# A change to a kernel

A Trainium2 kernel in raw Bass. Each change is traced through the code before it is run; then its result is given, and at the end why.

## The inputs

From the reference program:

~~~python
D_MODEL = 1024
BATCH = 1
SEQ = 512
DEPTH = 2
GLA_HEADS = 4
GLA_DK = 64
GLA_DV = 128
GLA_GATE_RANK = 16
GLA_GATE_TEMP = 16.0
GLA_CHUNK = 64
NSA_HEADS = 8
NSA_KV_GROUPS = 2
NSA_HPG = NSA_HEADS // NSA_KV_GROUPS
NSA_DH = 64
NSA_CMP_BLOCK = 32
NSA_CMP_STRIDE = 16
NSA_CMP_HIDDEN = 128
NSA_SEL_BLOCK = 64
NSA_TOPN = 16
NSA_WINDOW = 512
NSA_QBLOCK = 128
NSA_BRANCHES = 3
SGU_WIDTH = 2 * D_MODEL
SGU_GROUPS = 8
SGU_CHUNK = 128
FFN_HIDDEN = 4 * D_MODEL
NORM_EPS = 1e-6
NEG_BIG = -1e30
POS_BIG = 1e30
EVEN_PROJ_SIZES = (GLA_HEADS * GLA_DK, GLA_HEADS * GLA_DK, GLA_HEADS * GLA_DV, GLA_GATE_RANK, GLA_HEADS * GLA_DV, NSA_HEADS * NSA_DH, NSA_KV_GROUPS * NSA_DH, NSA_KV_GROUPS * NSA_DH, NSA_KV_GROUPS * NSA_DH, NSA_KV_GROUPS * NSA_DH, NSA_KV_GROUPS * NSA_DH, NSA_KV_GROUPS * NSA_DH, NSA_HEADS * NSA_BRANCHES)
EVEN_PROJ_WIDTH = sum(EVEN_PROJ_SIZES)
EVEN_MIX_WIDTH = GLA_HEADS * GLA_DV + NSA_HEADS * NSA_DH
DEPTH_2 = 1
GRID_W = 64
HEAD_DIM = 64
def setup_inputs(seed=0):
    out = dict(first_inputs(seed))
    for name, value in second_inputs(seed + 1).items():
        if name != "x":
            out[name + "_2"] = value
    return out
def setup_inputs(seed=0):
    import zlib
    import numpy as np
    out = dict(_drawn_inputs(seed))
    spreads = {}
    factors = {'nsa_gate_b': 4.689,
     'o_ln_g': 3.8,
     'o_ln_b': 22.564,
     'ln0_b_2': 2.8,
     'b_in_2': 8.0,
     'na_rpb_2': 42.814,
     'swa_sink_2': 64.0,
     'b_out_2': 3.355,
     'ln1_b_2': 2.782,
     'b_ff1_2': 6.871,
     'b_ff2_2': 3.332,
     'ln2_b_2': 2.795}
    for name, (base, spread) in spreads.items():
        noise = np.random.default_rng([zlib.crc32(name.encode()), seed]).standard_normal(out[name].shape)
        drawn = base * np.exp(spread * noise) if base else spread * noise
        out[name] = jnp.asarray(drawn.astype(out[name].dtype))
    for name, factor in factors.items():
        out[name] = (out[name] * factor).astype(out[name].dtype)
    return out
~~~

## The kernel

This version passes the check below. Parts that the changes do not touch are left out, as marked.

~~~python
from contextlib import ExitStack
import numpy as np
import concourse.bass as bass
from concourse import mybir
F32 = mybir.dt.float32
F32R = mybir.dt.float32r
BF16 = mybir.dt.bfloat16
ACT = mybir.ActivationFunctionType
ALU = mybir.AluOpType
AX = mybir.AxisListType
P = 128
T = 512
HT = T // 2
TB = T // P
D = 1024
KC = D // P
# ... lines 17 to 20 left out
HD = 64
# ... lines 22 to 31 left out
BASE, NP = {}, 0
# ... lines 33 to 35 left out
VEC, NV = {}, 0
# ... lines 37 to 39 left out
    VEC[_name] = NV
    NV += _n
CON, NC = {}, 0
# ... lines 43 to 63 left out
        _lo, _hi = max(0, _t - 1) * P, min(TB, _t + 2) * P
        PAIRS.append(("swa", _p, _t, _lo, _hi - _lo))
NU = len(PAIRS)
LAST_OF = {}
for _i, _u in enumerate(PAIRS):
# ... lines 69 to 74 stand in the diff
            i = n - first
            if name.startswith("ffn"):
                return "act" if i % 16 < 8 else "dve"
            if name == "sgu_in":
                return "gelu" if i < 16 else "dve"
# ... lines 80 to 83 left out
READS = {"act": [0], "dve": [0]}
for _n in range(NP):
    _r = panel_reader(_n)
    for _e in READS:
        READS[_e].append(READS[_e][-1] + (_r == _e))
NA_PAIRS = U_SWA - U_NA
BESIDE = set(range(BASE["mix2_in"] + 12, BASE["mix2_branch"]))
QUAD = (2, 3, 4, 5)
LED = ("ffn0", "ffn1", "mix2_in", "ffn2")
TAIL_AT = {"ffn0": 4, "sgu_out": 6, "ffn1": 7, "mix2_out": 9, "ffn2": 11}
NSA_FIRST, NSA_THEN = (7, 6, 4, 5), (2, 3, 0, 1)
BANK = []
# ... lines 96 to 130 left out
def build(nc, stream, x, vec, con, rope, cmp_pos, cmp_w1, cmp_w2, gate_w, w_s, b_s, rpb, mask, out, stop=None):
    with ExitStack() as ctx:
        sems = {}
        def sem(name):
            if name not in sems:
                sems[name] = ctx.enter_context(nc.semaphore(name))
            return sems[name]
# ... lines 138 to 153 left out
        spare = keep("spare", [P, T])
        rs = keep("rs", [P, T])
# ... lines 156 to 158 left out
        vecs = keep("vecs", [P, NV])
# ... lines 160 to 163 left out
        stat = keep("stat", [P, 16, 16])
# ... lines 165 to 167 left out
        def at(name, shape, kb, dt=F32):
            assert shared + int(kb * 1024) + int(np.prod(shape[1:])) * 4 <= nc.sbuf_usable_end, name
            return nc.alloc_sbuf_tensor_at(name, shape, dt, offset=shared + int(kb * 1024))
        xb = at("xb", [P, KC, 2, T], 0, F32R)
        acc = at("acc", [P, KC, T], 32)
# ... lines 173 to 178 stand in the diff
        g_v = at("g_v", [P, TB, T], 32)
        g_s = at("g_s", [P, 2 * TB, 2, P], 40)
        g_q = at("g_q", [P, 2, T], 48)
        g_k = at("g_k", [P, 2, T], 52)
        g_b = at("g_b", [P, 2, T], 56)
# ... lines 184 to 228 left out
        ps = [ctx.enter_context(nc.psum_tensor(f"ps{i}", [P, T], F32)) for i in range(8)]
        ident = cons[:, CON["ident"]:CON["ident"] + P]
        mean_w = cons[:, CON["mean"]:CON["mean"] + P]
        def col(table, i=0):
            return vecs[:, VEC[table] + i:VEC[table] + i + 1]
        def con_col(name):
            return cons[:, CON[name]:CON[name] + 1]
# ... lines 236 to 238 left out
        taken = {"act": sem("act_taken"), "dve": sem("dve_taken")}
        setup = sem("setup")
        def act_split(act, n, more=0, panels_more=0):
# ... lines 242 to 247 left out
            nc.scalar.activation(ring[:, m % RING, 0], raw[:, m % RING], ACT.Copy).then_inc(hi_done, 1)
        def dve_split(dve, n, more=0):
# ... lines 250 to 253 left out
            nc.vector.tensor_tensor(ring[:, m % RING, 1], raw[:, m % RING], ring[:, m % RING, 0].bitcast(F32),
                                    ALU.subtract).then_inc(lo_done, 1)
        def pe_free_bank(pe, bank, n, more=0):
            before = [m for m in range(max(0, n - 64), n) if bank in BANKS[m]]
            if before and panel_reader(before[-1]) != "gelu":
                r = panel_reader(before[-1])
                pe.wait_ge(taken[r], READS[r][before[-1] + 1] + more)
# ... lines 261 to 263 left out
        def pe_panel(pe, n, operand, ready=None, more=0, free_more=0, blocks=range(KC), bank=None, free=True,
# ... lines 265 to 268 left out
            bank = ps[BANK[n]] if bank is None else bank
            blocks = list(blocks)
            for i, k in enumerate(blocks):
                if ready is not None:
                    pe.wait_ge(ready[0], ready[1] + k + 1)
# ... lines 274 to 286 left out
        def act_item(act, i, dst, src):
            act.wait_ge(sem("xf_ready"), i + 1)
            nc.scalar.activation(dst[:, 0], src, ACT.Copy).then_inc(sem("xhi_ready"), 1)
        def pool_item(pool, i, dst, src):
            pool.wait_ge(sem("xhi_ready"), i + 1)
            nc.gpsimd.tensor_tensor(dst[:, 1], src, dst[:, 0].bitcast(F32), ALU.subtract).then_inc(sem("xlo_ready"), 1)
# ... lines 293 to 297 left out
        def half(s):
            return slice(HT * s, HT * s + HT)
        def act_square(act, i, k, src):
            if 8 * i + k >= 2:
                act.wait_ge(sem("sq_summed"), 8 * i + k - 1)
            nc.scalar.activation(sq[:, k % 2], src, ACT.Square).then_inc(sem("sq_ready"), 1)
        def pool_squares(pool, i):
            for k in range(1, KC - 1):
                pool.wait_ge(sem("sq_ready"), 8 * i + k + 1)
                pool.wait_ge(sem("sq_summed"), 8 * i + (k if k > 1 else 0))
                nc.gpsimd.tensor_tensor(part[:, :], sq[:, 0] if k == 1 else part[:, :], sq[:, k % 2], ALU.add)\
                    .then_inc(sem("sq_summed"), 2 if k == 1 else 1)
        def pe_squares(pe, i):
            pe.wait_ge(sem("sq_summed"), 8 * i + 7)
            nc.tensor.matmul(ps[7][:, :], mean_w, part[:, :], start=True, stop=False)
            pe.wait_ge(sem("sq_ready"), 8 * i + 8)
            nc.tensor.matmul(ps[7][:, :], mean_w, sq[:, 1], start=False, stop=True).then_inc(sem("sq_summed"), 1)
        STEPS = ([("rs", 0), ("step", 0), ("out", 0), ("step", 1), ("split", 0), ("step", 2), ("out", 1), ("step", 3),
                  ("out", 2), ("out", 3), ("split", 1), ("step", 4), ("step", 5), ("split", 2), ("step", 6), ("split", 3),
                  ("step", 7), ("last", 0)],
                 [("rs", 1)] + [("step", k) for k in range(7)] + [("split", 4), ("step", 7), ("last", 1), ("split", 5),
# ... lines 319 to 325 stand in the diff
                    n, bank = n0 + q, q // 2 + (0 if s else 4)
                    if s == 0:
# ... lines 328 to 334 stand in the diff
                                                  stop=(k == KC - 1 and w == 1))
                    if s == 1:
                        mm.then_inc(panel_done, 1)
                    elif q % 2 == 1:
                        mm.then_inc(sem("tail_a"), 1)
                    after(s, q)
        def pe_hold(pe, bank, count):
            for _ in range(count):
                nc.tensor.matmul(bank[:, :], ident, cons[:, CON["scan"]:CON["scan"] + HT], start=True, stop=True)
        HOLD = {"ffn0": (0, 3), "ffn1": (0, 3), "mix2_in": (7, 9), "ffn2": (3, 3)}
        def pe_quad(pe, name, ready, after):
            n0 = BASE[name]
            for s in range(2):
                for k in range(KC):
                    if s == 0 and k % 2 == 0:
                        pe.wait_ge(lo_done, n0 + k // 2 + 1)
                    if k == 0:
                        if s == 0:
                            pe_free(pe, n0 + 1)
                        pe_hold(pe, ps[QUAD[1]][:, half(s)], HOLD[name][s])
                    pe.wait_ge(*ready(s, k))
                    for c in range(4):
                        if s == 0 and k == 0:
                            pe_free(pe, n0 + c)
# ... lines 359 to 373 left out
        def tail_out(eng, name, s, p):
            n0, t0 = tail_base(name)
            if s == 0:
                eng.wait_ge(sem("tail_out"), t0 + p + 1)
            else:
                eng.wait_ge(taken["dve"], READS["dve"][n0 + 2 * p + 2])
        def dve_tail(dve, name, s, p, dst):
            n0, t0 = tail_base(name)
            if s == 0:
                dve.wait_ge(sem("tail_a"), t0 + p + 1)
            else:
                dve.wait_ge(panel_done, n0 + 2 * p + 2)
            src = ps[p if s else 4 + p][:, :].rearrange("p (c t) -> p c t", c=2)
            two = dst[:, 4 + 2 * p:6 + 2 * p, half(s)]
            ins = nc.vector.tensor_tensor(two, two, src, ALU.add)
            if s == 0:
                ins.then_inc(sem("tail_out"), 1)
            else:
                ins.then_inc(taken["dve"], 2)
        def act_post_full(act, r, k):
            nc.scalar.activation(xf[:, k], acc[:, k], ACT.Square).then_inc(sem("post_sq"), 1)
        def act_post_square(act, r, name, s, p):
# ... lines 396 to 398 left out
            nc.scalar.activation(xf[:, 2 * p:2 * p + 2, half(s)], acc[:, 4 + 2 * p:6 + 2 * p, half(s)], ACT.Square)\
                .then_inc(sem("post_sq"), 1)
        def pool_post_full(pool, r):
            pool.wait_ge(sem("base_ready"), 1 if r == 1 else 2)
            for k in range(4):
                pool.wait_ge(sem("post_sq"), 8 * r + k + 1)
                if k > 0:
                    pool.wait_ge(sem("post_part"), POST_PART[r] + k)
                nc.gpsimd.tensor_tensor(part[:, :], part[:, :], xf[:, k], ALU.add).then_inc(sem("post_part"), 1)
        def pool_post_half(pool, r, s, q):
            pool.wait_ge(sem("post_sq"), 8 * r + 4 + 2 * s + q // 2 + 1)
# ... lines 410 to 412 left out
        def pe_post(pe, r, s):
            if r == 0:
                pe.wait_ge(sem("post_part"), 5 * s + 5)
                nc.tensor.matmul(ps[6 + s][:, half(s)], mean_w, part[:, half(s)], start=True, stop=False)
                pe.wait_ge(sem("post_sq"), 4 * s + 4)
                nc.tensor.matmul(ps[6 + s][:, half(s)], mean_w, xf[:, 3, 0:HT], start=False, stop=False)
                mm = nc.tensor.matmul(ps[6 + s][:, half(s)], mean_w, xf[:, 3, HT:T], start=False, stop=True)
            else:
                pe.wait_ge(sem("post_part"), POST_PART[r] + (5 + s + 1 if r == 2 else 4 + 3 * s + 3))
                nc.tensor.matmul(ps[6 + s][:, half(s)], mean_w, part[:, half(s)], start=True, stop=False)
                pe.wait_ge(sem("post_sq"), 8 * r + (6 + s + 1 if r == 2 else 4 + 2 * s + 2))
                mm = nc.tensor.matmul(ps[6 + s][:, half(s)], mean_w, xf[:, 3, half(s)], start=False, stop=True)
            mm.then_inc(sem("post_summed"), 1)
        def act_post_sd(act, r, s):
            act.wait_ge(sem("post_summed"), 2 * r + s + 1)
            nc.scalar.activation(ps[6 + s][:, half(s)], ps[6 + s][:, half(s)], ACT.Sqrt,
                                 bias=con_col("eps6") if r in (0, 2) else 0.0).then_inc(sem("post_sd"), 1)
        def dve_post_rs(dve, chain, r, s):
            dve.wait_ge(sem("post_sd"), 2 * r + s + 1)
            chain(nc.vector.reciprocal(ps[6 + s][:, half(s)], ps[6 + s][:, half(s)]))
        def dve_post_scale(dve, r, s, k, g):
            nc.vector.scalar_tensor_tensor(out=acc[:, k, half(s)], in0=acc[:, k, half(s)], scalar=col("norm_g", g * KC + k),
                                           in1=ps[6 + s][:, half(s)], op0=ALU.mult, op1=ALU.mult).then_inc(sem("post_ready"), 1)
        def dve_post_add(dve, r, s, k):
            dve.wait_ge(sem("post_ready"), 16 * r + 8 * s + k + 1)
            nc.vector.tensor_tensor(h[:, k, half(s)], h[:, k, half(s)], acc[:, k, half(s)], ALU.add)\
                .then_inc(sem("h_ready"), 1)
# ... lines 440 to 464 left out
        def act_boundary(act, r, name, g_pre, square):
            def hi(s, k):
                act.wait_ge(sem("h_ready"), 16 * r + 8 * s + k + 1)
# ... lines 468 to 497 left out
        def pre_ready(name):
            return lambda s, k: (sem("pre_lo"), PRE_AT[name] + 8 * s + k + 1)
        def dve_pre_lo(dve, g, k):
            dve.wait_ge(sem("pre_hi"), k + 1)
            nc.vector.scalar_tensor_tensor(out=xa[:, k, 1], in0=h[:, k], scalar=col("norm_g", g * KC + k),
                                           in1=xa[:, k, 0].bitcast(F32), op0=ALU.mult, op1=ALU.subtract)\
# ... lines 504 to 508 left out
        def pe_pair(pe, n, ready):
# ... lines 510 to 512 left out
            for k in range(KC):
                pe.wait_ge(ready[0], ready[1] + k + 1)
# ... lines 515 to 529 left out
        def pool_mean_full(pool, m, src, ready):
            for k in range(1, 4):
                pool.wait_ge(*ready(k))
                if k > 1:
                    pool.wait_ge(sem("mean_part"), MEAN_PART[m] + k - 1)
                nc.gpsimd.tensor_tensor(part[:, :], src[:, 0] if k == 1 else part[:, :], src[:, k], ALU.add)\
                    .then_inc(sem("mean_part"), 1)
        def pe_mean(pe, m, s, src, ready):
            if m > 0:
                pe.wait_ge(sem("mean_part"), MEAN_PART[m] + 3)
                nc.tensor.matmul(ps[2 - 2 * s][:, half(s)], mean_w, part[:, half(s)], start=True, stop=False)
            for k in range(0 if m == 0 else 4, KC):
                pe.wait_ge(*ready(k))
                mm = nc.tensor.matmul(ps[2 - 2 * s][:, half(s)], mean_w, src[:, k, half(s)], start=(m == 0 and k == 0),
                                      stop=k == KC - 1)
            mm.then_inc(sem("mean_summed"), 1)
        def dve_centre(dve, m, s, k, src):
            if k == 0:
# ... lines 548 to 566 stand in the diff
            chain(nc.vector.reciprocal(ps[6 + s][:, half(s)], ps[6 + s][:, half(s)]))
        def dve_norm(dve, m, s, k, g):
            nc.vector.scalar_tensor_tensor(out=h[:, k, half(s)], in0=h[:, k, half(s)], scalar=col(g, k), in1=ps[6 + s][:, half(s)],
                                           op0=ALU.mult, op1=ALU.mult).then_inc(sem("normed"), 1)
        def act_ln_out(act, m, s, k, b):
            act.wait_ge(sem("normed"), 16 * m + 8 * s + k + 1)
            nc.scalar.activation(xa[:, k, 0, half(s)], h[:, k, half(s)], ACT.Identity, bias=col(b, k))\
                .then_inc(sem("ln_hi"), 1)
            act.wait_ge(sem("ln_hi"), 16 * m + 8 * s + k + 1)
            nc.scalar.activation(h[:, k, half(s)], h[:, k, half(s)], ACT.Identity, bias=col(b, k)).then_inc(sem("ln_h"), 1)
        def pool_ln_lo(pool, m, s, k):
            pool.wait_ge(sem("ln_h"), 16 * m + 8 * s + k + 1)
            nc.gpsimd.tensor_tensor(xa[:, k, 1, half(s)], h[:, k, half(s)], xa[:, k, 0, half(s)].bitcast(F32),
                                    ALU.subtract).then_inc(sem("ln_lo"), 1)
# ... lines 581 to 587 stand in the diff
            for j in range(4, 2 * KC):
                pe_panel(pe, base + j, xa if j < KC else xb, (sem("ff_lo"), u0) if j == KC else None)
            def turn(g):
                for j in range(2 * KC):
                    n = base + j
                    if j < 4:
                        pe.wait_ge(taken["dve"], READS["dve"][base] + KC * (g - 1) + 4 + j + 1)
                    else:
                        r = panel_reader(n - 4)
                        pe.wait_ge(taken[r], READS[r][n - 3] + KC * g)
                    pe_panel(pe, n, xa if j < KC else xb,
                             (sem("ff_lo"), u0 + KC * g) if j == KC else None, more=2 * KC * g, free=False,
                             bank=ps[j % 4])
            with pe.Fori(1, 3) as g:
                turn(g)
# ... lines 603 to 610 stand in the diff
            def panel(g, j):
                if j >= 1 and j <= KC:
                    act.wait_ge(sem("ff_sq"), u0 + j + KC * g)
                    nc.scalar.activation(xb[:, j - 1, 0], ffsq[:, (j - 1) % 2], ACT.Copy).then_inc(sem("ff_hi"), 1)
                if j < KC:
# ... lines 616 to 619 left out
                    b = 0.0 if bias is None else vecs[:, bass.ds(VEC[bias] + j + KC * g, 1)]
                    at = QUAD[j] if g is first and j < 4 else j % 4
                    nc.scalar.activation(relu[:, j % 2], ps[at][:, :], ACT.Relu, bias=b).then_inc(taken["act"], 1)
            first = 0
            for j in range(2 * KC):
# ... lines 625 to 627 left out
                if s == "ffn2" and j < KC:
                    nc.scalar.activation(acc[:, j], h[:, j], ACT.Identity, scale=ALPHA, bias=col("b_ff2", j))\
                        .then_inc(sem("acc_begun"), 1)
                if squares is not None and j >= KC:
                    act_square(act, squares, j - KC, h[:, j - KC])
# ... lines 633 to 636 left out
            for j in range(2 * KC - 4):
                act_split(act, base + 6 * KC + j)
                if squares is not None and j == 2:
                    act.wait_ge(sem("sq_summed"), 8 * squares + KC)
                    nc.scalar.activation(part[:, :], ps[7][:, :], ACT.Square, scale=ROOT8, bias=con_col("eps8"))\
                        .then_inc(sem("base_ready"), 1)
# ... lines 643 to 648 left out
        def post_full(act, s, r, k):
            n = tail_base(s)[0] - 4 + k
            act.wait_ge(taken["dve"], READS["dve"][n + 1])
            act_post_full(act, r, k)
        def dve_ffn(dve, s):
            base = BASE[s]
            u0 = 4 * KC * FFNS.index(s)
            def square(g, j):
                dve.wait_ge(taken["act"], READS["act"][base] + j + 1 + KC * g)
# ... lines 658 to 660 left out
                nc.vector.tensor_tensor(xb[:, j, 1], ffsq[:, j % 2], xb[:, j, 0].bitcast(F32),
                                        ALU.subtract).then_inc(sem("ff_lo"), 1)
            def gather(g, j):
# ... lines 664 to 668 left out
                else:
                    if g is first:
                        dve.wait_ge(sem("acc_begun"), k + 1)
                    else:
                        dve.wait_ge(taken["dve"], READS["dve"][base] + k + 1 + KC * (g - 1))
                    ins = nc.vector.tensor_tensor(acc[:, k], acc[:, k], src, ALU.add)
# ... lines 675 to 688 left out
                    else:
                        gather(g, j)
            for j in range(2 * KC - 4):
                dve_split(dve, base + 6 * KC + j)
                if j < KC:
# ... lines 694 to 699 stand in the diff
            kind, p, t, k0, nk = PAIRS[i]
            if i >= 1:
                pe.wait_ge(sem("at_max" if PAIRS[i - 1][0] == "na" else "at_probs"), 2 * i)
            q = {"na": a_q, "swa": w_q}.get(kind, n_q)
            k = {"sel": n_k[:, 0], "win": n_k[:, 1], "na": a_k[:, p], "swa": w_k[:, 0]}[kind]
# ... lines 705 to 781 left out
        def act_attention(act, first, last, buffers, early, beside, out):
            probs, turned = buffers
            for i in range(first, last + 2):
                if i < last:
                    kind, p, t, k0, nk = PAIRS[i]
                    for g in range(2):
# ... lines 788 to 792 left out
                        nc.scalar.activation(probs[:, i % 2, g, 0:nk], src, ACT.Exp, bias=stat[:, NMAX, s:s + 1],
                                             accum_out=stat[:, SUM, s:s + 1]).then_inc(sem("at_probs"), 1)
# ... lines 795 to 872 left out
        def dve_outs(dve, name, count, scale=None):
            for k in range(4):
# ... lines 875 to 877 left out
                bank = ps[4 + (count + k) % 2][:, :]
# ... lines 879 to 889 left out
        def act_value(act, n, bias=0.0):
# ... lines 891 to 914 left out
        def _(sp):
            sp.dma_start(cons[:, :], con).then_inc(setup, 16)
            sp.dma_start(vecs[:, :], vec).then_inc(setup, 16)
# ... lines 918 to 939 left out
        def _(pool):
# ... lines 941 to 968 left out
            for s in range(2):
                for q in range(3):
                    for c in range(2):
                        if q == 0 and c == 0:
                            continue
                        pool.wait_ge(sem("post_sq"), 4 * s + q + 1)
                        if 2 * q + c > 1:
                            pool.wait_ge(sem("post_part"), 5 * s + 2 * q + c - 1)
                        nc.gpsimd.tensor_tensor(part[:, half(s)], xf[:, 0, 0:HT] if 2 * q + c == 1 else part[:, half(s)],
                                                xf[:, q, half(c)], ALU.add).then_inc(sem("post_part"), 1)
# ... lines 979 to 983 left out
            pool.wait_ge(sem("h_ready"), 4 * KC)
# ... lines 985 to 989 left out
            for k in range(2 * KC):
                pool.wait_ge(sem("xhi_ready"), ITEM["sgu"] + k + 1)
                nc.gpsimd.tensor_tensor(ylo[:, k].rearrange("p (t d) -> p t d", t=TB),
                                        u[:, k].rearrange("p (t d) -> p t d", t=TB),
                                        yhi[:, :, k * P:(k + 1) * P].bitcast(F32), ALU.subtract)\
                    .then_inc(sem("xlo_ready"), 1)
            for k in range(1, 6):
                pool.wait_ge(sem("post_sq"), 16 + k + 1)
                if k > 1:
                    pool.wait_ge(sem("post_part"), POST_PART[2] + k - 1)
                nc.gpsimd.tensor_tensor(part[:, :], xf[:, 0] if k == 1 else part[:, :], xf[:, k % 4], ALU.add)\
                    .then_inc(sem("post_part"), 1)
            for s in range(2):
                pool.wait_ge(sem("post_sq"), 16 + 6 + s + 1)
                pool.wait_ge(sem("post_part"), POST_PART[2] + 5 + s)
# ... lines 1005 to 1010 stand in the diff
            for q in range(3):
                pool_post_half(pool, 3, 1, q)
            pool.wait_ge(panel_done, BASE["ffn1"] + 64)
            pool.dma_start(ropes[:, :, :], rope).then_inc(sem("rope_in"), 16)
# ... lines 1015 to 1022 left out
            def mask_rpb(hd):
                pool.wait_ge(sem(f"rpb_in{hd % 4}"), 16 * (hd // 4 + 1))
                v = t2[:, hd % 4].rearrange("p (s c) -> p s c", c=NA_W)
                m = cons[:, CON["nacol"]:CON["nacol"] + NA_W].unsqueeze(1).to_broadcast([P, 14, NA_W])
                nc.gpsimd.tensor_tensor(v, v, m, ALU.add).then_inc(sem("rpb_masked"), 1)
# ... lines 1028 to 1038 left out
            def pool_ln(m, name, src, lo):
                n0 = tail_base(name)[0]
# ... lines 1041 to 1048 left out
        def _(pe):
# ... lines 1050 to 1082 left out
            def gla_outputs(first):
# ... lines 1084 to 1087 left out
                for t in (first, first + 1):
                    for odd in range(2):
                        bank = ps[(6 if t % 2 else 4) + odd]
# ... lines 1091 to 1096 left out
                for t in (first, first + 1):
                    for p in range(2):
                        for odd in range(2):
                            bank = ps[(6 if t % 2 else 4) + odd]
# ... lines 1101 to 1240 left out
            for s in range(2):
                for j in range(4):
# ... lines 1243 to 1247 left out
                    bank = ps[NSA_THEN[j] if s else NSA_FIRST[j]]
# ... lines 1249 to 1258 left out
            def sums(r):
                def tail(s, q):
                    if s == 1 and q == 0:
                        pe_post(pe, r, 0)
                def quad(s, k):
                    if s == 0 and k == 2:
                        pe_post(pe, r, 1)
                return tail, quad
# ... lines 1267 to 1279 left out
            for s in range(2):
                for k in range(KC):
                    if s == 0 and k % 2 == 0:
                        pe.wait_ge(lo_done, B + k // 2 + 1)
                    if s == 0 and k == 0:
                        pe.wait_ge(taken["dve"], READS["dve"][B - 4])
                    if s == 1 and k == 0:
                        pe_hold(pe, ps[V_BANKS[0][2]][:, half(0)], 4)
                    pe.wait_ge(*pre_ready("sgu_in")(s, k))
                    v_blocks(0, k, (2 * s, 2 * s + 1))
                    sums(1)[1](s, k)
            for g in range(1, 4):
                if g == 1:
                    pe.wait_ge(taken["dve"], READS["dve"][B])
# ... lines 1294 to 1350 left out
            for s in range(2):
                pe_free_bank(pe, 0 if s else 4, O + 12)
                for q in range(4):
# ... lines 1354 to 1361 left out
                                                  stop=(i == 1 and k == KC - 1 and w == 1))
                    if s == 1:
                        mm.then_inc(panel_done, 1)
                        if q == 0:
# ... lines 1366 to 1378 stand in the diff
                n = M2 + i
                pe_panel(pe, n, xa)
                if n - 1 in VT:
                    pe_value(pe, n - 1)
# ... lines 1383 to 1386 left out
            def beside_na(i):
# ... lines 1388 to 1391 left out
                for c in range(6):
# ... lines 1393 to 1398 left out
                    pe.wait_ge(taken["act"], READS["act"][M2 + 13 + c])
# ... lines 1400 to 1410 left out
            for c in range(KC):
                n = BASE["mix2_branch"] + c
                pe_panel(pe, n, xb, (sem("o_lo"), 0) if c == 0 else None, blocks=range(4), last=False)
                if c >= 2:
                    pe.wait_ge(sem("branch_taken"), c - 1)
                pe_panel(pe, n, xb, (sem("o_lo"), 0) if c == 0 else None, blocks=range(4, 8), free=False,
                         bank=ps[6 + c % 2])
            for k in range(4):
                pe_panel(pe, BASE["mix2_out"] + k, xs, item_ready("mixed") if k == 0 else None)
            def pe_ln(m, name, src):
                n0, t0 = tail_base(name)
                def tail(s, q):
                    if s == 1 and q == 0:
                        pe_mean(pe, m, 0, src, lambda k: (sem("tail_out"), t0 + k // 2 - 1))
# ... lines 1425 to 1432 left out
            tail, quad = pe_ln(1, "mix2_out", h)
# ... lines 1434 to 1438 left out
        def _(act):
# ... lines 1440 to 1448 left out
            nc.scalar.activation(ps[7][:, :], ps[7][:, :], ACT.Sqrt, bias=con_col("eps6")).then_inc(sem("pre_sd"), 1)
# ... lines 1450 to 1456 left out
            def gla_logs():
                for p in range(2):
                    chain(nc.scalar.activation(g_t[:, p], g_t[:, p], ACT.Exp, scale=-1.0))
                for p in range(2):
                    nc.scalar.activation(g_t[:, p], g_t[:, p], ACT.Ln, bias=con_col("one")).then_inc(sem("gla_ln"), 1)
# ... lines 1462 to 1481 left out
            def gla_out(t):
                for odd in range(2):
                    bank = ps[(6 if t % 2 else 4) + odd]
# ... lines 1485 to 1488 left out
            for i in range(21):
                n = M0 + i
                act_split(act, n)
                if i == 0:
                    act.wait_ge(taken["dve"], 1)
                    nc.scalar.activation(misc[32:64, :], misc[32:64, :], ACT.Sigmoid,
                                         bias=vecs[32:64, VEC["nsa_gate_b"]:VEC["nsa_gate_b"] + 1])\
# ... lines 1496 to 1515 left out
                if i == 19:
                    act.wait_ge(sem("gla_ssq"), TB)
                    nc.scalar.activation(stat[:, 1, 0:16], stat[:, 0, 0:16], ACT.Sqrt, scale=1.0 / P,
                                         bias=con_col("eps6")).then_inc(sem("gla_sd"), 1)
# ... lines 1520 to 1563 left out
            def square_nsa(s, q):
                if s == 0:
                    act.wait_ge(sem("tail_out"), q + 1)
                else:
                    act.wait_ge(taken["dve"], READS["dve"][BASE["mix0_nsa"] + q + 1])
                if s == 1:
                    if q < 3:
                        act.wait_ge(sem("post_part"), max(1, 2 * q + 1))
                    else:
                        act.wait_ge(sem("post_summed"), 1)
                nc.scalar.activation(xf[:, q].rearrange("p (c t) -> p c t", c=2), acc[:, 2 * q:2 * q + 2, half(s)], ACT.Square)\
                    .then_inc(sem("post_sq"), 1)
# ... lines 1576 to 1591 left out
            def v_copy(t):
                v_sums(0, t)
                nc.scalar.activation(v_tok[:, t, 0:T], ps[V_BANKS[0][t]][:, :], ACT.Copy).then_inc(sem("v_copied"), 1)
            def pre_square(k):
                if k >= 4:
                    act.wait_ge(sem("pre_part"), max(1, k - 4))
                nc.scalar.activation(xf[:, k % 4], h[:, k], ACT.Square).then_inc(sem("pre_sq"), 1)
# ... lines 1599 to 1608 left out
            nc.scalar.activation(ps[2][:, :], ps[2][:, :], ACT.Sqrt, bias=con_col("eps6")).then_inc(sem("pre_sd"), 1)
# ... lines 1610 to 1614 left out
            for t in range(TB):
                nc.scalar.activation(v_tok[:, t, 0:T], v_tok[:, t, 0:T], ACT.Gelu_apprx_tanh,
                                     scale=stat[:, 15, TB + t:TB + t + 1]).then_inc(sem("v_gelu"), 1)
            for g in range(1, 4):
# ... lines 1619 to 1622 left out
                for t in range(TB):
                    v_sums(g, t)
                    nc.scalar.activation(v_tok[:, t, g * T:(g + 1) * T], ps[V_BANKS[g][t]][:, :], ACT.Gelu_apprx_tanh,
                                         scale=stat[:, 15, TB + t:TB + t + 1]).then_inc(sem("v_gelu"), 1)
                act_split(act, B + 4 * g + 4)
            for i in range(2 * KC):
# ... lines 1629 to 1631 left out
                act.wait_ge(taken["dve"], READS["dve"][n + 1])
                nc.scalar.activation(u[:, i], u[:, i], ACT.Gelu_apprx_tanh).then_inc(sem("u_gelu"), 1)
                if i == 1:
                    act.wait_ge(sem("wsum_ready"), 1)
                    for c in range(2):
                        ins = nc.scalar.activation(wsum[:, 4 * c:4 * c + 4].rearrange("p g d -> p (g d)"), ps[4 + c][:, :],
                                                   ACT.Copy, scale=float(D))
                    ins.then_inc(sem("wsum_out"), 1)
                    act.wait_ge(sem("vn_var"), TB)
                    nc.scalar.activation(stat[:, 1, 0:TB], stat[:, 0, 0:2 * TB:2], ACT.Sqrt, bias=con_col("eps6"))\
# ... lines 1642 to 1647 left out
            def square_out(s, q):
                if q == 3:
                    if s == 0:
                        act.wait_ge(sem("tail_out"), TAIL_AT["sgu_out"] + 1)
                        act.wait_ge(sem("post_part"), POST_PART[2] + 3)
                    else:
                        act.wait_ge(taken["dve"], READS["dve"][B + 16])
                    nc.scalar.activation(xf[:, 2:4, half(s)], acc[:, 6:8, half(s)], ACT.Square).then_inc(sem("post_sq"), 1)
            for j in range(13):
                act_split(act, B + j)
                if j >= 2 and j % 2 == 0:
                    k = j // 2 - 1
                    act.wait_ge(taken["dve"], READS["dve"][B + j])
                    if k >= 4:
# ... lines 1662 to 1680 stand in the diff
                    split_to("mix2_in", 1 + (0, 2, 5).index(k))
            for k in range(KC):
                act_var_square(act, 0, 1, k, lnsq)
            act_var_sd(act, 0, 1)
            for k in range(KC):
                act_ln_out(act, 0, 1, k, "ln0_b")
            for q in (4, 5, 6):
                split_to("mix2_in", q)
            for i in range(12):
# ... lines 1690 to 1692 left out
                b = col("b_in", i)
                if i < 4:
                    quad_out(act, "mix2_in", i)
                    nc.scalar.activation(a_q[:, i], ps[BANK[n]][:, :], ACT.Identity, bias=bqa[:, i:i + 1],
                                         scale=HD ** -0.5).then_inc(taken["act"], 1)
                elif i < 8:
                    copy_out(n, a_k[:, i - 4], ACT.Identity, bias=b)
# ... lines 1700 to 1721 left out
            def sigmoid(j):
                act.wait_ge(taken["act"], READS["act"][BASE["mix2_gate"] + j + 1])
# ... lines 1724 to 1764 left out
        def _(dve):
# ... lines 1766 to 2017 left out
            dve.wait_ge(taken["act"], READS["act"][BASE["mix0_nsa"]])
# ... lines 2019 to 2032 left out
            nc.vector.reciprocal(stat[:, 15, TB:2 * TB], stat[:, 15, 0:TB]).then_inc(sem("v_rs"), 1)
# ... lines 2034 to 2046 left out
            def mix_bias(k):
# ... lines 2048 to 2050 left out
                nc.vector.scalar_tensor_tensor(out=bmix[:, k], in0=wsum[:, k // 2], scalar=col("sgu_b", k), in1=bs[:, k // 2],
                                               op0=ALU.mult, op1=ALU.add).then_inc(sem("bmix"), 1)
            def v_normalise(t):
                nc.vector.tensor_scalar(v_tok[:, t], v_tok[:, t], stat[:, 5, 2 * t:2 * t + 1], stat[:, 2, t:t + 1],
                                        ALU.subtract, ALU.mult).then_inc(sem("v_normed"), 1)
            def mix_out(k):
                dve.wait_ge(sem("mixed_v"), k + 1)
                dve.wait_ge(sem("bmix"), k + 1)
                bias = bmix[:, k].unsqueeze(1).to_broadcast([P, TB, P])
# ... lines 2060 to 2065 left out
                nc.vector.tensor_tensor(u[:, k], u[:, k], sq[:, k % 2], ALU.mult).then_inc(sem("xf_ready"), 1)
            for i in range(2 * KC):
# ... lines 2068 to 2071 left out
                nc.vector.tensor_tensor(u[:, i], ps[BANK[n]][:, :], rs[:, :], ALU.mult).then_inc(taken["dve"], 1)
# ... lines 2073 to 2092 left out
            def out_sgu(s, q):
                if q == 3:
# ... lines 2095 to 2099 left out
                    ins = nc.vector.tensor_copy(acc[:, 6:8, half(s)], src)
                    if s == 0:
                        ins.then_inc(sem("tail_out"), 1)
                    else:
                        ins.then_inc(taken["dve"], 4)
            for j in range(13):
                dve_split(dve, B + j)
                if j % 2 == 1:
                    dve.wait_ge(panel_done, B + j + 1)
                    nc.vector.tensor_copy(acc[:, j // 2], ps[BANK[B + j]][:, :]).then_inc(taken["dve"], 2)
            dve_boundary(dve, chain, 2, 5, "ffn1", 6, out_sgu)
# ... lines 2111 to 2144 stand in the diff
            for q in (4, 5, 6):
                split_to("mix2_in", q)
            def rope_out(c):
                dve.wait_ge(sem("rope_turn"), c + 1)
                s = HD ** -0.5 if c < 4 else 1.0
                nc.vector.scalar_tensor_tensor(out=rtmp2[0][:, :], in0=rtmp[:, c % 2], scalar=s, in1=ropes[:, 0],
                                               op0=ALU.mult, op1=ALU.mult)
                chain(nc.vector.scalar_tensor_tensor(out=rtmp2[1][:, :], in0=ps[3][:, :], scalar=s,
                                                     in1=ropes[:, 1], op0=ALU.mult, op1=ALU.mult))
                dst = w_q[:, c] if c < 4 else w_k[:, 0]
                nc.vector.tensor_tensor(dst, rtmp2[0][:, :], rtmp2[1][:, :], ALU.add).then_inc(sem("rope_out"), 1)
# ... lines 2156 to 2200 left out
            for k in range(4):
                dve_split(dve, B + k)
                dve.wait_ge(panel_done, B + k + 1)
                nc.vector.tensor_tensor(h[:, k], h[:, k], ps[BANK[B + k]][:, :], ALU.add).then_inc(taken["dve"], 1)
# ... lines 2205 to 2235 left out
def packed(inputs):
# ... lines 2237 to 2302 left out
        for half in (0, ROPE_HALF):
# ... lines 2304 to 2313 left out
    def stacked(m):
        return np.tile(m.reshape(2, HD, P).transpose(1, 0, 2).reshape(HD, 2 * P), (2, 1))
# ... lines 2316 to 2337 left out
~~~

## The check

Each version is built for the chip and then run in the instruction-level simulator with its race detector on. The run must end, and the outputs must be finite and agree with the reference within bounds. A version can fail by a data race, a semaphore race, a deadlock, NaN or inf, wrong values, a read of memory that it has not written, or a refusal by the build. The simulator fills memory that was never written with NaN and refuses most reads of bytes that still belong to an earlier tile.

## Change 1, to the kernel above

~~~diff
--- before.py
+++ after.py
@@ -69,6 +69,8 @@
     LAST_OF[("nsa" if _u[0] in ("sel", "win") else _u[0], _u[1])] = _i
 ENDS = {_i: _n for _n, _i in LAST_OF.items()}
 ROOT8 = float(np.sqrt(8e-6))
+ROOT8_LN = float(np.sqrt(8e-5))
+GAIN = 14
 def panel_reader(n):
     for name, first, count in [(s, BASE[s], c) for s, c in STAGES]:
         if first <= n < first + count:
@@ -173,6 +175,7 @@
         relu = at("relu", [P, 2, T], 48)
         ffsq = at("ffsq", [P, 2, T], 52)
         lnsq = at("lnsq", [P, KC, HT], 48)
+        lneps = at("lneps", [P, T], 56)
         xfh = nc.alloc_sbuf_tensor_at("xfh", [P, KC, HT], F32, offset=xf_at)
         g_at = at("g_at", [P, 4, TB, P], 0)
         g_ke = at("g_ke", [P, 2, TB, 2, P], 8)
@@ -319,7 +322,7 @@
                                                                   ("split", 6)])
         def tail_base(name):
             return BASE[name] + dict(STAGES)[name] - 4, TAIL_AT[name]
-        def pe_tail(pe, name, operand, after):
+        def pe_tail(pe, name, operand, after, inside=lambda s, q, k: None):
             n0, _ = tail_base(name)
             for s in range(2):
                 for q in range(4):
@@ -328,7 +331,10 @@
                         pe.wait_ge(lo_done, n + 1)
                     if q % 2 == 0:
                         pe_free_bank(pe, bank, n0)
+                    if name == "ffn1" and bank == 5:
+                        pe.wait_ge(sem("base_centred"), KC)
                     for k in range(KC):
+                        inside(s, q, k)
                         for w, xx in ((0, 0), (0, 1), (1, 0)):
                             mm = nc.tensor.matmul(ps[bank][:, half(q % 2)], ring[:, n % RING, w, k * P:(k + 1) * P],
                                                   operand[:, k, xx, half(s)], start=(k == 0 and w == 0 and xx == 0),
@@ -548,19 +554,78 @@
                 dve.wait_ge(sem("mean_summed"), 2 * m + s + 1)
             nc.vector.tensor_tensor(h[:, k, half(s)], src[:, k, half(s)], ps[2 - 2 * s][:, half(s)], ALU.subtract)\
                 .then_inc(sem("centred"), 1)
+        def pool_base_sum(pool):
+            pool.wait_ge(sem("h_ready"), 48)
+            for k in range(1, KC):
+                if k > 1:
+                    pool.wait_ge(sem("base_sum"), k - 1)
+                nc.gpsimd.tensor_tensor(spare[:, :], h[:, 0] if k == 1 else spare[:, :], h[:, k], ALU.add)\
+                    .then_inc(sem("base_sum"), 1)
+        def pe_base_mean(pe):
+            pe.wait_ge(sem("base_sum"), KC - 1)
+            nc.tensor.matmul(ps[5][:, :], mean_w, spare[:, :], start=True, stop=True).then_inc(sem("base_mean"), 1)
+        def dve_base_centre(dve, k):
+            dve.wait_ge(sem("base_mean"), 1)
+            dve.wait_ge(sem("sq_ready"), 8 * 2 + KC)
+            nc.vector.tensor_tensor(h[:, k], h[:, k], ps[5][:, :], ALU.subtract).then_inc(sem("base_centred"), 1)
+        def acc_final(s, k):
+            n0, t0 = tail_base("ffn1")
+            if k < 4:
+                return taken["dve"], READS["dve"][n0 - 4 + k + 1]
+            if s == 0:
+                return sem("tail_out"), t0 + k // 2 - 1
+            return taken["dve"], READS["dve"][n0 + 2 * (k // 2) - 2]
+        def pe_gain_mean(pe, s, blocks):
+            for k in blocks:
+                pe.wait_ge(*acc_final(s, k))
+                if k == 0:
+                    pe.wait_ge(sem("gain"), 1)
+                    pe.wait_ge(sem("base_ready"), 2)
+                mm = nc.tensor.matmul(ps[2 - 2 * s][:, half(s)], stat[:, GAIN, k:k + 1].to_broadcast([P, P]),
+                                      acc[:, k, half(s)], start=k == 0, stop=k == KC - 1)
+                if k == KC - 1:
+                    mm.then_inc(sem("mean_summed"), 1)
+        def act_scale_sd(act, s):
+            act.wait_ge(sem("post_summed"), 2 * 3 + s + 1)
+            nc.scalar.activation(rs[:, half(s)], ps[6 + s][:, half(s)], ACT.Sqrt).then_inc(sem("post_sd"), 1)
+            act.wait_ge(sem("post_sd"), 2 * 3 + s + 1)
+            nc.scalar.activation(lneps[:, half(s)], rs[:, half(s)], ACT.Square, scale=ROOT8_LN).then_inc(sem("eps_sq"), 1)
+        def dve_gain(dve, s, k):
+            if k == 0:
+                dve.wait_ge(sem("mean_summed"), s + 1)
+            dve.wait_ge(sem("post_sq"), 8 * 3 + (k + 1 if k < 4 else 4 + 2 * s + k // 2 - 1))
+            nc.vector.scalar_tensor_tensor(out=acc[:, k, half(s)], in0=acc[:, k, half(s)], scalar=col("norm_g", 7 * KC + k),
+                                           in1=ps[2 - 2 * s][:, half(s)], op0=ALU.mult, op1=ALU.subtract)\
+                .then_inc(sem("gained"), 1)
+        def dve_base_scale(dve, s, k):
+            if k == 0:
+                dve.wait_ge(sem("post_sd"), 2 * 3 + s + 1)
+                dve.wait_ge(sem("base_centred"), KC)
+            nc.vector.tensor_tensor(h[:, k, half(s)], h[:, k, half(s)], rs[:, half(s)], ALU.mult)\
+                .then_inc(sem("base_scaled"), 1)
+        def dve_join(dve, s, k):
+            dve.wait_ge(sem("base_scaled"), 8 * s + k + 1)
+            dve.wait_ge(sem("gained"), 8 * s + k + 1)
+            nc.vector.tensor_tensor(h[:, k, half(s)], h[:, k, half(s)], acc[:, k, half(s)], ALU.add)\
+                .then_inc(sem("centred"), 1)
         def act_var_square(act, m, s, k, squares):
             act.wait_ge(sem("centred"), 16 * m + 8 * s + k + 1)
             if s == 1 and k == 0:
                 act.wait_ge(sem("var_summed"), 2 * m + 1)
             nc.scalar.activation(squares[:, k], h[:, k, half(s)], ACT.Square).then_inc(sem("var_sq"), 1)
         def pe_var(pe, m, s, squares):
+            if m == 0:
+                pe.wait_ge(sem("eps_sq"), s + 1)
+                nc.tensor.matmul(ps[6 + s][:, half(s)], mean_w, lneps[:, half(s)], start=True, stop=False)
             for k in range(KC):
                 pe.wait_ge(sem("var_sq"), 16 * m + 8 * s + k + 1)
-                mm = nc.tensor.matmul(ps[6 + s][:, half(s)], mean_w, squares[:, k], start=k == 0, stop=k == KC - 1)
+                mm = nc.tensor.matmul(ps[6 + s][:, half(s)], mean_w, squares[:, k], start=k == 0 and m > 0,
+                                      stop=k == KC - 1)
             mm.then_inc(sem("var_summed"), 1)
         def act_var_sd(act, m, s):
             act.wait_ge(sem("var_summed"), 2 * m + s + 1)
-            nc.scalar.activation(ps[6 + s][:, half(s)], ps[6 + s][:, half(s)], ACT.Sqrt, bias=con_col("eps5"))\
+            nc.scalar.activation(ps[6 + s][:, half(s)], ps[6 + s][:, half(s)], ACT.Sqrt,
+                                 bias=con_col("eps5") if m > 0 else 0.0)\
                 .then_inc(sem("var_sd"), 1)
         def dve_var_rs(dve, chain, m, s):
             dve.wait_ge(sem("var_sd"), 2 * m + s + 1)
@@ -581,7 +646,7 @@
         def ln_ready(m):
             return lambda s, k: (sem("ln_lo"), 16 * m + 8 * s + k + 1)
         FFNS = ("ffn0", "ffn1", "ffn2")
-        def pe_ffn(pe, s, ready, after, squares=None, tail=None):
+        def pe_ffn(pe, s, ready, after, squares=None, tail=None, inside=lambda s, q, k: None):
             base = BASE[s]
             u0 = 4 * KC * FFNS.index(s)
             pe_quad(pe, s, ready, after)
@@ -603,8 +668,10 @@
             for j in range(2 * KC - 4):
                 if j == 1 and squares is not None:
                     pe_squares(pe, squares)
+                    if s == "ffn1":
+                        pe_base_mean(pe)
                 pe_panel(pe, base + 6 * KC + j, xa if j < KC else xb, (sem("ff_lo"), u0 + 3 * KC) if j == KC else None)
-            pe_tail(pe, s, xb, tail)
+            pe_tail(pe, s, xb, tail, inside)
         def act_ffn(act, s, bias=None, r=None, squares=None):
             base = BASE[s]
             u0 = 4 * KC * FFNS.index(s)
@@ -694,6 +761,8 @@
                     square(last, j)
                 else:
                     gather(last, j)
+                if s == "ffn1" and 2 <= j < 2 + KC:
+                    dve_base_centre(dve, j - 2)
             dve_split(dve, base + 7 * KC + 4)
         rows = (slice(0, HD), slice(HD, P))
         def pe_scores(pe, i):
@@ -1005,6 +1074,7 @@
                 nc.gpsimd.tensor_tensor(part[:, half(s)], part[:, half(s)], xf[:, 2, half(s)], ALU.add)\
                     .then_inc(sem("post_part"), 1)
             pool_squares(pool, 2)
+            pool_base_sum(pool)
             pool_post_full(pool, 3)
             for q in range(3):
                 pool_post_half(pool, 3, 0, q)
@@ -1366,13 +1436,20 @@
                             pe_post(pe, 2, 0)
                     elif q == 3:
                         mm.then_inc(sem("tail_a"), 1)
-            pe_ffn(pe, "ffn1", pre_ready("ffn1"), sums(2)[1], 2, sums(3)[0])
-            pe_mean(pe, 0, 0, h, lambda k: (sem("h_ready"), 48 + k + 1))
+            def tail3(s, q):
+                if (s, q) == (0, 3):
+                    pe_gain_mean(pe, 0, range(6))
+                if (s, q) == (1, 0):
+                    pe_post(pe, 3, 0)
+            def inside3(s, q, k):
+                if (s, q, k) == (1, 0, 3):
+                    pe_gain_mean(pe, 0, (6, 7))
+            pe_ffn(pe, "ffn1", pre_ready("ffn1"), sums(2)[1], 2, tail3, inside3)
             pe_var(pe, 0, 0, lnsq)
+            pe_gain_mean(pe, 1, range(KC))
             pe_post(pe, 3, 1)
             def quad0(s, k):
                 if s == 0 and k == 7:
-                    pe_mean(pe, 0, 1, h, lambda i: (sem("h_ready"), 48 + KC + i + 1))
                     pe_var(pe, 0, 1, lnsq)
             pe_quad(pe, "mix2_in", ln_ready(0), quad0)
             for i in range(4, 12):
@@ -1662,19 +1739,21 @@
                         act.wait_ge(sem("post_part"), POST_PART[2] + 1)
                     nc.scalar.activation(xf[:, k % 4], acc[:, k], ACT.Square).then_inc(sem("post_sq"), 1)
             act_boundary(act, 2, "ffn1", 6, square_out)
+            nc.scalar.activation(stat[:, GAIN, 0:KC], vecs[:, VEC["norm_g"] + 7 * KC:VEC["norm_g"] + 8 * KC], ACT.Copy,
+                                 scale=1.0 / D).then_inc(sem("gain"), 1)
             act_ffn(act, "ffn1", r=3, squares=2)
             def split_to(name, q):
                 act_split(act, BASE[name] + q - AHEAD)
             for p in range(2):
                 act_post_square(act, 3, "ffn1", 0, p)
-            act_post_sd(act, 3, 0)
+            act_scale_sd(act, 0)
+            for k in range(KC):
+                act_var_square(act, 0, 0, k, lnsq)
             for p in range(2):
                 act_post_square(act, 3, "ffn1", 1, p)
+            act_var_sd(act, 0, 0)
             split_to("mix2_in", 0)
-            for k in range(KC):
-                act_var_square(act, 0, 0, k, lnsq)
-            act_var_sd(act, 0, 0)
-            act_post_sd(act, 3, 1)
+            act_scale_sd(act, 1)
             for k in range(KC):
                 act_ln_out(act, 0, 0, k, "ln0_b")
                 if k in (0, 2, 5):
@@ -2111,34 +2190,29 @@
             dve_ffn(dve, "ffn1")
             def split_to(name, q):
                 dve_split(dve, BASE[name] + q - AHEAD)
-            def post3(s, k):
-                dve_post_scale(dve, 3, s, k, 7)
-                if k >= 1:
-                    dve_post_add(dve, 3, s, k - 1)
-                if k == KC - 1:
-                    dve_post_add(dve, 3, s, k)
+            def rejoin(s):
+                for k in range(KC):
+                    dve_base_scale(dve, s, k)
+                    if k > 0:
+                        dve_join(dve, s, k - 1)
+                dve_join(dve, s, KC - 1)
             for p in range(2):
                 dve_tail(dve, "ffn1", 0, p, acc)
-            dve_post_rs(dve, chain, 3, 0)
             for k in range(KC):
-                post3(0, k)
-                if k in (3, 7):
-                    dve_tail(dve, "ffn1", 1, k // 4, acc)
+                dve_gain(dve, 0, k)
+            rejoin(0)
+            for p in range(2):
+                dve_tail(dve, "ffn1", 1, p, acc)
+            dve_var_rs(dve, chain, 0, 0)
+            dve_norm(dve, 0, 0, 0, "ln0_g")
+            split_to("mix2_in", 0)
+            for k in range(1, KC):
+                dve_norm(dve, 0, 0, k, "ln0_g")
+                if k in (3, 5, 7):
+                    split_to("mix2_in", (k - 1) // 2)
             for k in range(KC):
-                dve_centre(dve, 0, 0, k, h)
-            split_to("mix2_in", 0)
-            dve_var_rs(dve, chain, 0, 0)
-            for k in range(KC):
-                dve_norm(dve, 0, 0, k, "ln0_g")
-            dve_post_rs(dve, chain, 3, 1)
-            post3(1, 0)
-            post3(1, 1)
-            for k in range(2, KC):
-                post3(1, k)
-                if k in (2, 4, 6):
-                    split_to("mix2_in", k // 2)
-            for k in range(KC):
-                dve_centre(dve, 0, 1, k, h)
+                dve_gain(dve, 1, k)
+            rejoin(1)
             dve_var_rs(dve, chain, 0, 1)
             for k in range(KC):
                 dve_norm(dve, 0, 1, k, "ln0_g")
~~~

### Trace

1. The diff, in order.
 - Constants `ROOT8_LN` and `GAIN = 14`.
 - Buffer `lneps` at 56 KiB of the shared area, 2 KiB long.
 - `pe_tail` gains `inside` and a wait on `base_centred` for bank 5 in ffn1.
 - New helpers: `pool_base_sum` (spare), `pe_base_mean` (ps[5]), `dve_base_centre` (h), `pe_gain_mean` (ps[2], ps[0]), `act_scale_sd` (rs, lneps), `dve_gain` (acc), `dve_base_scale` and `dve_join` (h).
 - `pe_var` and `act_var_sd` take the epsilon as a matmul when m is 0.
 - `pe_ffn` and `dve_ffn` call the base helpers for ffn1.
 - The Pool, PE, ACT and DVE sequences around the ffn1 tail are reordered. The r=3 post scale and add and the m=0 centring go.

2. Algebra. The old result was LN(h + g·acc/sd). The new input is sd·(h − mean h) + (g·acc − mean(g·acc)), which is sd times the centred old one, so its variance is sd² times the old and its epsilon must be 1e-5·sd². `lneps` is (sqrt(8e-5)·sd)² = 8e-5·sd². `mean_w` sums 128 partitions with weight 1/1024, a factor of 1/8, giving 1e-5·sd². The gain mean uses g/D from `scale=1.0 / D` and sums eight blocks of 128 partitions. The base mean is `mean_w` over the eight-block sum in `spare`. The values agree.

3. Base sum. Pool waits `h_ready` 48, which is three boundaries of 16. k=1 reads h[0] and h[1]; k=2 waits base_sum 1; k=7 waits 6; the total is 7. PE waits `KC - 1` = 7. Pool can reach this after `pool_squares(2)`, whose last wait needs no later PE event. Whether `spare` has other users in omitted lines is not visible.

4. Is h overwritten while being read? `dve_base_centre` waits base_mean 1, so Pool's reads are done, and `sq_ready` 24, the last square of index 2. ACT's high-half reads at the boundary precede those squares in its FIFO. The low halves from DVE are covered as well: PE waits for their `pre_lo` counts in `pe_quad` before it issues the base mean. The ffn1 loop has j = 0..11; centring runs at j = 2..9, all eight k, none missed.

5. Bank ps[5]. It held QUAD[3] in the first ffn1 group, and ACT read it at j=3. Later groups use `ps[j % 4]` with waits on `taken`, so PE has seen that read. The base mean is issued at j=1 of the last group. The next PE write is tail s=1, q=2 (bank 2//2+4 = 5), guarded by `base_centred` 8. DVE centring needs base_mean, already issued by PE, and `sq_ready` 24, which `pe_squares` waits for before it, so no cycle arises.

6. Bank ps[2]. Does `pe_gain_mean(0)` at (0,3) start while DVE still reads panel n0−2 there? The k=0 wait covers only panel n0−4. But q=3 of s=0 first waits `lo_done, n + 1` with n = n0+3. `split_to` starts at `BASE - AHEAD`, straight after `dve_split(base+7*KC+4)`, suggesting that this last split supplies panel n0+3, behind every gather on DVE. The Trainium skill calls VectorE strict FIFO, so the gathers precede that increment. AHEAD itself is omitted.

7. The first gain mean. Blocks 0..3 wait READS up to n0; blocks 4 and 5 wait tail_out t0+1; blocks 6 and 7, inside (1,0,3), wait t0+2. DVE issues both s=0 tails before any gain, and PE has raised tail_a twice by (0,3). `mean_summed` becomes 1. The group stays open in bank 2 while PE writes bank 4, a different zero region.

8. The second gain mean writes ps[0] half 1. DVE's tail reads of bank 0 were covered by t0+2 in step 7. Blocks 4,5 wait READS[n0+2] and blocks 6,7 wait READS[n0+4], which match the `dve_tail` increments of 2.

9. In-place acc. `dve_gain` waits mean_summed for PE's reads, and post_sq for ACT's: s=0 gives 25..28, then 29 and 30; s=1 gives 31 and 32 for the tail blocks. The order full squares, half 0, half 1 gives those same counts.

10. sd and eps. `act_scale_sd(0)` waits post_summed 7, writes rs half 0, raises post_sd to 7, waits 7, then writes lneps and raises eps_sq to 1. `pe_var(0,0)` waits eps_sq 1 before restarting ps[6], after ACT's read of it. For s=1 the values are 8, 8 and 2 on ps[7]. The lneps matmul carries start=True and the k=0 square does not, so there is one group.

11. Deadlock walk. PE tail s=1 runs without needing DVE's s=1 work. ACT: square(0), scale_sd(0) from pe_post at (1,0), then var squares needing centred 1..8. DVE: tail(0), gain(0), rejoin(0) needing post_sd 7, giving centred 8. Then DVE tail(1) needs panel_done, ACT squares it, and var_sd(0,0) needs pe_var, which now has eight squares. DVE continues through var_rs and norm. PE meanwhile issues gain_mean(1) and pe_post(3,1), both before pe_quad. ACT does scale_sd(1) before ln_out. At quad (0,7), `pe_var(0, 1)` needs gain(1) and rejoin(1), which no longer need PE. It closes.

12. Splits. DVE split 0 follows norm 0, and ACT split 0 follows var_sd. Splits 1, 2 and 3 sit at ACT ln k=0, 2, 5 and DVE norm k=3, 5, 7; DVE norms wait on no ACT ln output. PE's `lo_done` for quad k=2 is reached.

13. rejoin. Each join k waits base_scaled and gained 8s+k+1; base scale k+1 is issued before join k. centred reaches 8, then 16, as `act_var_square` expects. The last join follows base scale 7.

14. Legality. `dve_gain` has one PSUM tensor, one SBUF tensor and a pointer scalar. Pool stays in SBUF. The broadcast stationary operand is F32 within partition rows, stepping 0 only in the free dimension. `rs` is written by ACT after sgu reads long finished.

15. Memory. lnsq ends at 48+8 = 56 KiB; lneps takes 56..58. `g_b` at 56 belongs to an earlier stage. Where ropes and the mix2 buffers lie is omitted; the ropes DMA fires after panel_done `BASE["ffn1"] + 64` and would race if placed there. Likewise, later waits on `h_ready` above 48 and users of stat row 14 cannot be seen. Printed consumers use `ln_lo` or `centred` instead.

16. Weighing. No printed line yields a fault. The riskiest new access is the PE write to ps[2] at (0,3), closed by `pe.wait_ge(lo_done, n + 1)`; the residual risk is a hidden tenant of lneps or spare, which would be a race. The forecast is a pass.

Verdict before the run: it passes the check (chance of passing: 71 in 100).

### Result

The version failed with a data race.

~~~text
PsumBankConflict: PSUM bank conflict (core 0): PE WRITE(ps0) and the earlier DVE READ(ps0) both use PSUM bank 0, partitions 0-31, and nothing orders them: the earlier instruction is DVE instruction #1063 and engine PE is only synchronized with DVE instructions through #1062.
Prior Instruction I-16682 : DVE TensorTensor out=[dt.float32@acc_68_set+2304:[[4096, 128], [512, 2], [1, 256]]] in=[dt.float32@acc_68_set+2304:[[4096, 128], [512, 2], [1, 256]], dt.float32@ps0_set:[[512, 128], [1, 512]]] op=AluOpType.add  update:S[dve_taken]+=2
Current Instruction I-7268 :  PE Matmult wait:S[base_ready]>=2 out=[dt.float32@ps0_set+256:[[512, 128], [1, 256]]] in=[dt.float32@acc_68_set+256:[[4096, 128], [1, 256]], dt.float32@stat_64_set+224:[[256, 128], [0, 128]]] start_tensor_calc=True stop_tensor_calc=False tile_size=(128, 128) tile_position=(0, 0) 
~~~

## Trying a fix

The message names a PE matmul into `ps0` at offset 256, reading `acc` at 256: the first block of `pe_gain_mean(pe, 1, range(KC))`. The DVE add #1063 reads `ps0` and writes `acc` at 2304 = 4*512 + 256, which is `dve_tail(dve, "ffn1", 1, 0, acc)`. Tail s=1 uses banks 0 and 1, while t0+2 in step 8 covers only banks 4 and 5. At k=0 the new helper waits for `READS[n0 - 3]`, `gain` and `base_ready`. `pe_var(0, 0)` has brought PE only as far as the last join of half 0, #1062. The count for the `ps0` read, `READS[n0 + 2]`, is waited for only at k=4, after the bank is written. That wait must precede the first matmul. Taking `acc_final(s, 4)` at k=0 also orders the `ps[2]` restart explicitly.

~~~diff
--- before.py
+++ after.py
@@ -580,4 +580,5 @@
                 pe.wait_ge(*acc_final(s, k))
                 if k == 0:
+                    pe.wait_ge(*acc_final(s, 4))
                     pe.wait_ge(sem("gain"), 1)
                     pe.wait_ge(sem("base_ready"), 2)
~~~

For s=1 the first matmul now waits until DVE's tail add has released `ps0`. For s=0 it waits for `tail_out` t0+1, behind every ffn1 gather. Both waits already stood at k=4 of the same call, and no PE work needed by DVE lies between, so no cycle or count changes. The remaining risk is a second fault behind this one: an unseen tenant of `lneps`, `rs` or stat row 14, or a left-out wait on `h_ready`. Chance of passing: 80 in 100.

The patched version passed the check.

The run confirms that waiting for the s=1 tail's count before the first matmul into `ps0` cures the race; no chip ran it. The call serves both halves, so it adds order for s=0: blocks 0 to 3 of the first gain mean now wait for `tail_out` t0+1 as well, which gives up their overlap with the first tail add. Limiting the wait to s=1 would keep that overlap.

## Why change 1 failed

By the Trainium skill's page on PSUM, a TensorE write and a VectorE read of one bank and quadrant need an order between them. Before the change, `pe_mean(pe, 0, 1, ...)` waited for `h_ready` 57, which DVE raises only after both s=1 tails. A chip is exposed too: an overlap raises `PSUM_COLLISION` and can spoil the read, and an earlier PE write would replace half 1 before it is added.

The trace in hindsight. Step 8 went wrong: "DVE's tail reads of bank 0 were covered by t0+2 in step 7". It checked the waits of blocks 4 to 7, whereas the bank is first written at block 0, where `acc_final(1, 0)` gives only READS[n0-3].

The same inversion spoils two other steps. Step 7 says that PE "writes bank 4" while the bank 2 group is open; the tail of s=1 writes bank 0. Step 5 places the bank 5 guard at "s=1, q=2 (bank 2//2+4 = 5)"; it is s=0, q=2. Neither slip makes another fault, since banks 0 and 2 differ and `base_centred` needs no tail.

Step 15 left a possible tenant of `lneps` open, and step 16 one of `lneps` or `spare`. The patched version keeps both buffers and passes. Step 16 is wrong where it says "No printed line yields a fault" and calls the write to ps[2] the riskiest: the printed lines hold the fault, and it is the write to ps[0].

To carry over. When a reduction is moved to start before or beside the evacuation of its target bank, check the wait on its first matmul against the last reader of that bank, evaluating both bank formulas for each s. Waits on later operand blocks come too late to protect the first write.
